# A change to a kernel

A Trainium2 kernel in Tile. Each change is traced through the code before it is run; then its result is given, and at the end why.

## The inputs

From the reference program:

~~~python
D_MODEL = 1024
BATCH = 1
SEQ = 512
DEPTH = 2
BLOCK = 128
EPS = 1e-6
HEAD_DIM = 64
SB_HEADS = 8
SW_HEADS = 8
SW_KV_HEADS = 2
SW_GROUP = SW_HEADS // SW_KV_HEADS
WINDOW = 128
SB_WIDTH = SB_HEADS * HEAD_DIM
SW_Q_WIDTH = SW_HEADS * HEAD_DIM
SW_KV_WIDTH = SW_KV_HEADS * HEAD_DIM
EVEN_SPLITS = [SB_WIDTH, SB_WIDTH, SB_WIDTH, SW_Q_WIDTH, SW_KV_WIDTH, SW_KV_WIDTH]
EVEN_IN_WIDTH = sum(EVEN_SPLITS)
EVEN_OUT_WIDTH = SB_WIDTH + SW_Q_WIDTH
REL_BUCKETS = 32
REL_MAX_DIST = 128
MLA_HEADS = 16
MLA_NOPE_DIM = 64
MLA_ROPE_DIM = 32
MLA_V_DIM = 64
MLA_Q_RANK = 384
MLA_KV_RANK = 256
MLA_DOWN_WIDTH = MLA_Q_RANK + MLA_KV_RANK + MLA_ROPE_DIM
ROPE_THETA = 10000.0
FFN_HIDDEN = -(-8 * D_MODEL // (3 * 256)) * 256
N_EVEN = (DEPTH + 1) // 2
N_ODD = DEPTH // 2
F32 = jnp.float32
DEPTH_2 = 1
MIX_DIM = D_MODEL
RWKV_HEADS = 8
RWKV_HEAD_DIM = 64
RWKV_DIM = RWKV_HEADS * RWKV_HEAD_DIM
LORA_W = 64
LORA_A = 64
LORA_G = 128
DIFF_HEADS = 4
DIFF_HEAD_DIM = 64
Q_BLOCK = 128
def setup_inputs(seed=0):
    out = dict(first_inputs(seed))
    for name, value in second_inputs(seed + 1).items():
        if name != "x":
            out[name + "_2"] = value
    return out
def setup_inputs(seed=0):
    import zlib
    import numpy as np
    out = dict(_drawn_inputs(seed))
    spreads = {}
    factors = {'even_sinks': 2.958,
     'mla_q_norm': 8.0,
     'mla_kv_norm': 7.014,
     'k_k_2': 8.0,
     'ln_x_b_2': 5.959,
     'lambda_q1_2': 4.301,
     'lambda_k1_2': 4.157,
     'lambda_q2_2': 5.789,
     'conv_b_2': 3.486}
    for name, (base, spread) in spreads.items():
        noise = np.random.default_rng([zlib.crc32(name.encode()), seed]).standard_normal(out[name].shape)
        drawn = base * np.exp(spread * noise) if base else spread * noise
        out[name] = __import__('jax').numpy.asarray(drawn.astype(out[name].dtype))
    for name, factor in factors.items():
        out[name] = (out[name] * factor).astype(out[name].dtype)
    return out
~~~

## The kernel

This version passes the check below. Parts that the changes do not touch are left out, as marked.

~~~python
import math
from contextlib import ExitStack
import numpy as np
import concourse.bass as bass
import concourse.tile as tile
from concourse import mybir
F32 = mybir.dt.float32
F32R = mybir.dt.float32r
I32 = mybir.dt.int32
AF = mybir.ActivationFunctionType
ALU = mybir.AluOpType
AX = mybir.AxisListType
# ... lines 13 to 26 left out
    def tile(self, shape, dtype, tag=None, name=None, bufs=None):
        self.n += 1
        return self.pools[(self.n - 1) % len(self.pools)].tile(shape, dtype, tag="p", name=name)
HALVES = slice(0, 256), slice(256, 512)
class Edge:
    def __init__(self, net):
        self.net, self.qs = net, [[], []]
        self.sums = net.pb[3].tile([128, S], F32, tag="p", name="sums")
# ... lines 35 to 45 left out
    def norm(self, i):
        net, nc, tt = self.net, self.net.nc, slice(2 * i, 2 * i + 2)
        n = len(self.qs[i])
        for j, q in enumerate(self.qs[i]):
            for t in (2 * i, 2 * i + 1):
                nc.tensor.matmul(self.sums[:, t:t + 1], q[:, t * 128:t * 128 + 128], net.ones[:, 0:1],
                                 start=j == 0 and t == 2 * i, stop=j == n - 1, skip_group_check=True)
        v = net.sm.tile([128, 2], F32, tag="v4", name="v4", bufs=4)
        nc.vector.tensor_scalar(out=v, in0=self.sums[:, tt], scalar1=1.0 / D, scalar2=1e-6, op0=ALU.mult, op1=ALU.add)
# ... lines 55 to 57 left out
    def spread(self, i):
        nc = self.net.nc
        ps = self.sums[:, 256:512]
        nc.tensor.matmul(ps, self.net.ones, self.dg[:, 2 * i:2 * i + 2, :].rearrange("p a b -> p (a b)"), start=True, stop=True)
        nc.scalar.copy(out=self.r[:, HALVES[i]], in_=ps)
class Net:
    def __init__(self, tc, A, stack, dbg=None):
# ... lines 65 to 67 left out
        self.wp = stack.enter_context(tc.tile_pool(name="wp", bufs=3))
        self.xp = stack.enter_context(tc.tile_pool(name="xp", bufs=1))
        self.sm = stack.enter_context(tc.tile_pool(name="sm", bufs=2))
        self.wk = stack.enter_context(tc.tile_pool(name="wk", bufs=2))
# ... lines 72 to 79 left out
        self.pb = [self.pool(stack, f"p{i}", n, PSUM) for i, n in enumerate((2, 3, 2, 1))]
    def banks(self, *ids):
        return Banks([self.pb[i] for i in ids])
    def load(self):
        nc, A = self.nc, self.A
        self.early = {}
        for k in range(NT):
            nc.sync.dma_start(out=self.x[k], in_=A["xT"][k])
            if k in (0, 2, 4):
                self.early[k // 2] = raw = self.wp.tile([128, 1024], F32, tag="raw", name="raw", bufs=3)
                nc.sync.dma_start(out=raw, in_=A["w_va"][k // 2])
        nc.sync.dma_start(out=self.ident, in_=A["ident"])
    def trig(self):
        nc = self.nc
        pos = self.xp.tile([128, S], I32, tag="xh0", name="posi")
# ... lines 95 to 117 left out
    def pool(self, stack, name, bufs=1, space=None):
        kw = {"reuse_waits": "tile"} if space is None else {"space": space}
        return stack.enter_context(self.tc.tile_pool(name=name, bufs=bufs, **kw))
    def chunk(self, ap, eng=None, raw=None, parts=None):
        nc, n = self.nc, ap.shape[-1]
        if raw is None:
            raw = self.wp.tile([128, 1024], F32, tag="raw", name="raw", bufs=3)
            nc.sync.dma_start(out=raw[:, :n], in_=ap)
        hi, lo = parts or [self.wp.tile([128, 1024], F32R, tag=n_, name=n_, bufs=2) for n_ in ("whi", "wlo")]
        nc.scalar.copy(out=hi[:, :n], in_=raw[:, :n])
# ... lines 128 to 157 left out
    def split(self, hi, lo, src, eng=None):
        self.nc.scalar.copy(out=hi, in_=src)
        (eng or self.nc.vector).tensor_sub(out=lo, in0=src, in1=f(hi))
    def prep(self, k, src, g, xh, xl, c=slice(0, S), tag="acc"):
        nc = self.nc
        src_, src, xh, xl = src, src[:, c], xh[:, c], xl[:, c]
        nc.scalar.activation(out=xh, in_=src, func=AF.Copy, scale=g)
        nc.vector.scalar_tensor_tensor(out=xl, in0=src, scalar=g, in1=f(xh), op0=ALU.mult, op1=ALU.subtract)
        self.squares(k, src_, c, tag)
    def rsqrt(self, v, shape, tag, tables=False):
# ... lines 168 to 171 left out
        if tables:
            nc.scalar.activation(out=t, in_=v, func=AF.Ln)
            nc.scalar.activation(out=y, in_=t, func=AF.Exp, scale=-0.5)
# ... lines 175 to 186 left out
    def bcast(self, psp, col, name, tag="r"):
# ... lines 188 to 195 left out
        nc.scalar.copy(out=r, in_=ps)
# ... lines 197 to 212 left out
    def even_attn(self):
        nc, A = self.nc, self.A
        with ExitStack() as st:
            pp = self.pool(st, "ea", 1)
            w2 = self.pool(st, "eaw", 2)
            pg, pz, pa, pv = [self.banks(i) for i in range(4)]
            self.load()
# ... lines 220 to 228 left out
            col, rbc = self.rms(pa, D, 1e-6, "rbc", "a")
# ... lines 230 to 233 left out
            for t in range(4):
                nc.scalar.activation(out=va[:, t, :], in_=pss[t], func=AF.Copy, scale=col[:, t:t + 1])
            R = slice(0, 64), slice(64, 128)
            def queries(wap, scale, tag):
# ... lines 238 to 240 left out
                nc.vector.scalar_tensor_tensor(out=qt, in0=psq, scalar=scale, in1=rbc, op0=ALU.mult, op1=ALU.mult)
                qq = [w2.tile([128, S], F32R, tag=f"{tag}q{e}", name="qq", bufs=EB[3] if tag == "b" else 2) for e in range(2)]
                ql = w2.tile([128, S], F32R, tag=tag + "l", name="ql", bufs=EB[tag == "b"])
                for e in range(2):
                    nc.scalar.copy(out=qq[e][R[e]], in_=qt[R[e]])
# ... lines 246 to 248 left out
            def keys(wap, pool, tag):
# ... lines 250 to 254 left out
                for e in range(2):
                    nc.scalar.copy(out=kk[e][R[e]], in_=kt[R[e]])
# ... lines 257 to 262 left out
            def sb_pair(p, qkt, es=""):
# ... lines 264 to 269 left out
                if es != "0":
                    outs[p] = pp.tile([128, S], F32, name=f"o{p}")
                    nc.scalar.copy(out=outs[p], in_=po)
            def sw_pair(p, q, es=""):
# ... lines 274 to 276 left out
                for e in [int(c) for c in es or "01"]:
                    self.sw_head(p + 4 * e, q[e], kb[e], vb, o, bias, (pa, "a"), (pz, "s") if p > 1 else (pa, "a"), w2)
# ... lines 279 to 290 left out
            nc.scalar.copy(out=vb, in_=pst)
            bias = self.sw_bias(pp, w2, pa)
# ... lines 293 to 308 left out
        return self.project_out([(pg, "g"), (pz, "s"), (pa, "a"), (pg, "g"), (pz, "s"), (pa, "a"), (pz, "s")], "w_outa", oh, ol, CUT[0])
    def sb_head(self, qk, tri, v, po, pz, w2):
# ... lines 311 to 315 left out
        for kb in (3, 2, 1, 0):
# ... lines 317 to 330 left out
            if kb == 3:
                parts, ws = (sp,), (tri_f, one_f)
            else:
# ... lines 334 to 337 left out
                parts, ws = (sh, sl), (tri_r, one_r)
            for part in parts:
# ... lines 340 to 343 left out
            later.append((kb, n, parts, ws[1]))
# ... lines 345 to 350 left out
    def sw_bias(self, pp, w2, pa):
# ... lines 352 to 359 left out
        ps = pa.tile([128, S], F32, tag="a", name="psbias")
# ... lines 361 to 369 left out
    def sw_head(self, h, q, k, vb, o, bias, pa, pb, w2):
        nc = self.nc
        za = pa[0].tile([128, S], F32, tag=pa[1], name="za")
        zb = pa[0].tile([128, S], F32, tag=pa[1], name="zb")
# ... lines 374 to 380 left out
        for n, z, a, b in blocks:
            nc.vector.tensor_tensor_reduce(out=s[:, a:a + b], in0=z, in1=bias[:, h, 256 - b:256], op0=ALU.add,
                                           op1=ALU.min, scale=1.0, scalar=BIG, accum_out=st[:, n:n + 1])
        nc.vector.tensor_scalar(out=st[:, 0:4], in0=st[:, 0:4], scalar1=self.nsink[:, h:h + 1], scalar2=None, op0=ALU.min)
        for n, z, a, b in blocks:
            nc.scalar.activation(out=s[:, a:a + b], in_=s[:, a:a + b], func=AF.Exp, scale=-1.0, bias=st[:, n:n + 1],
# ... lines 387 to 394 left out
        for lo, hi in ((0, 4), (4, 7)):
            pt = pb[0].tile([128, S], F32, tag=pb[1], name="pt")
            for i in range(lo, hi):
                nc.tensor.transpose(pt[:, (i - lo) * 128:(i - lo) * 128 + 128], s[:, where[i][2]:where[i][2] + 128], self.ident)
            eng = nc.vector.tensor_copy if lo else nc.scalar.copy
# ... lines 400 to 402 left out
        po = pb[0].tile([128, S], F32, tag=pb[1], name="pw")
# ... lines 404 to 407 left out
        nc.scalar.copy(out=o[r], in_=po[r])
    def project_out(self, banks, w, oh, ol, cut):
        v_, g_ = self.nc.vector, self.nc.gpsimd
# ... lines 411 to 415 left out
        with self.tc.tile_pool(name="po", bufs=1, side="right") as pw, self.tc.manual_schedule(engines={mybir.EngineType.PE}):
# ... lines 417 to 421 left out
            for i, c in enumerate(HALVES):
                for m in range(8):
                    p_, n_ = banks[(8 * i + m) % len(banks)]
                    ps = p_.tile([128, S], F32, tag=n_, name="pso")[:, 0:256]
                    if not i:
                        ws.append([pw.tile([128, n], F32R, name=f"w{j}{m}") for j in "hl"])
                        self.chunk(self.A[w][m][:, cut * 128:], g_ if m in PJL else None, None, ws[m])
# ... lines 429 to 442 left out
    def mla_attn(self):
        nc, A = self.nc, self.A
        with ExitStack() as st:
# ... lines 446 to 480 left out
            for half in range(2):
                hi, lo = self.chunk(A["w_mv"][half])
                for t in range(4):
# ... lines 484 to 488 left out
                    nc.scalar.activation(out=va[:, t, half * 512:half * 512 + 512], in_=ps, func=AF.Copy, scale=ckv[:, t:t + 1])
            psr = pg.tile([128, S], F32, tag="g", name="psr")
            nc.tensor.matmul(psr, sel, c, start=True, stop=True)
            for i in range(2):
                nc.scalar.copy(out=ke[0][i][64:128], in_=psr[64:128])
                nc.scalar.copy(out=ke[1][i][0:64], in_=psr[0:64])
# ... lines 495 to 525 left out
                    self.split(qp[0], qp[1], qt[:, 128:], nc.gpsimd if MQL[e] else None)
                    q.append((qt, *qp))
                po = pv.tile([128, S], F32, tag="o", name="po")
                for e in range(2):
                    c = slice((2 * p + e) * 64, (2 * p + e) * 64 + 64)
                    for b in range(4):
                        s, sm = self.scores(q[e], kt[e], b, mask, take, take)
                        n = 128 * b + 128
                        (nc.vector if b == 3 else nc.gpsimd).tensor_scalar(out=s[:, :n], in0=s[:, :n], scalar1=sm[:, 2:3], scalar2=None, op0=ALU.mult)
                        self.values(po[64 * e:64 * e + 64], lambda kb: va[:, kb, c], s, b, take, take)
                self.split(oh[p], ol[p], po)
        return self.project_out([(pg, "g"), (pt, "t"), (pg, "g"), (pz, "s"), (pt, "t"), (pz, "s")], "w_mo", oh, ol, CUT[1])
    def turns(self, where):
        n = dict.fromkeys(where, 0)
        def take(name, shape=[128, S], dtype=F32):
            p_, tag, bufs = where[name][n[name] % len(where[name])]
            n[name] += 1
            return p_.tile(shape, dtype, tag=tag, name=name, bufs=bufs)
        return take
    def scores(self, q, kt, b, table, ps, w2, total=None):
        nc = self.nc
        n = 128 * b + 128
        z = ps("z")
        s = w2("s")
        st = self.sm.tile([128, 4], F32, tag="smst", name="smst", bufs=4)
        if b and isinstance(q, tuple):
            c = slice(b * 128 - 128, b * 128)
            self.mm3(z[:, :n], q[1][:, c], q[2][:, c], kt[1][:, 0:n], kt[2][:, 0:n], True, True)
        else:
            if isinstance(q, tuple):
                q, kt = q[0], kt[0]
            nc.tensor.matmul(z[:, :n], q[:, b * 128:b * 128 + 128], kt[:, 0:n], start=True, stop=True)
        nc.vector.tensor_tensor_reduce(out=s[:, :n], in0=z[:, :n], in1=table[:, 512 - n:512], op0=ALU.add, op1=ALU.min,
                                       scale=1.0, scalar=3.0e38, accum_out=st[:, 0:1])
        nc.scalar.activation(out=s[:, :n], in_=s[:, :n], func=AF.Exp, scale=-1.0, bias=st[:, 0:1],
                             accum_out=st[:, 1:2] if total is None else total)
        if total is None:
            nc.vector.reciprocal(out=st[:, 2:3], in_=st[:, 1:2])
        return s, st
    def values(self, po, v, s, b, pt, w2):
        self.weighted(po, v, self.turned(s, b, pt, w2), b)
    def turned(self, s, b, pt, w2):
        nc = self.nc
        n = 128 * b + 128
        t = pt("t")
        for kb in range(b + 1):
            c = slice(kb * 128, kb * 128 + 128)
            nc.tensor.transpose(t[:, c], s[:, c], self.ident)
        w = w2("w")
        (nc.scalar.copy if b % 2 else nc.vector.tensor_copy)(out=w[:, :n], in_=t[:, :n])
        return w
    def weighted(self, po, v, w, b):
        nc = self.nc
        for kb in range(b + 1):
            nc.tensor.matmul(po[:, b * 128:b * 128 + 128], v(kb), w[:, kb * 128:kb * 128 + 128], start=kb == 0, stop=kb == b)
    def parts4(self, t, piece, eng=None):
        T = [], []
        for i in range(2):
            hi, lo = piece(), piece()
            self.split(hi, lo, t[:, 2 * i:2 * i + 2, :], eng)
            T[0].append(hi)
            T[1].append(lo)
        return T
    def product(self, ps, w, t, start):
        for j in range(2):
            c = ps[:, 256 * j:256 * j + 256]
            for k in range(4):
                o = 512 * j + 128 * k
                (wh, wl), (th, tl) = [p[:, o:o + 128] for p in w], [p[k // 2][:, k % 2, :] for p in t]
                first = start and j == 0 and k == 0
                for n, (l, r) in enumerate(((wh, th), (wh, tl), (wl, th))):
                    self.nc.tensor.matmul(c, l, r, start=first and n == 0, stop=k == 3 and n == 2, skip_group_check=True)
    def sevenths(self, w, npairs, T, pool, w2, banks, place, done, at, after):
        nc = self.nc
        v_, g_, s_ = nc.vector, nc.gpsimd, nc.scalar
        two = lambda t: t.rearrange("p (a b) -> p a b", a=2)
        raws = self.turns({"r": [(self.wp, "raw", 3)] * 3 + [(pool, "raw", RAWS)] * RAWS,
                           "h": [(self.wp, "whi", 2)] * 2 + [(pool, "whi", 1)] * W3,
                           "l": [(self.wp, "wlo", 2)] * 2 + [(pool, "wlo", 1)] * W3})
        def load(p, b):
# ... lines 606 to 611 stand in the diff
            return hi, lo
        ahead = []
        def first(a11):
            p1 = banks.tile([128, S], F32, name="p1")
            self.product(p1, parts(a11), T[0], True)
            s1 = w2.tile([128, S], F32, tag="s1", name="s1", bufs=AHEAD + 1)
            s_.copy(out=s1, in_=p1)
            return p1, s1
        for p in range(AHEAD):
            ahead.append(first(load(p, 0)))
            at(p)
        for p in range(AHEAD):
            self.product(ahead[p][0], parts(load(p, 1), g_ if p in APL else None), T[1], False)
            at(AHEAD + p)
        yield
# ... lines 627 to 663 stand in the diff
    def ffn(self, i, edge):
        nc, A = self.nc, self.A
        v_, g_ = nc.vector, nc.gpsimd
        with ExitStack() as st:
            pp = self.pool(st, "ff", 1)
            w2 = self.pool(st, "ffw", 2)
            pw = st.enter_context(self.tc.tile_pool(name="ffr", bufs=1, side="right"))
            pg = self.banks(*FFB[i])
            place = lambda n: pp.tile([128, 4, 256], F32R if n != "y" else F32, tag="a", name=n, bufs=2 * ROUND + 2)
            own = iter([(pp, f"t{j}") for j in range(12)] + [(self.xp, f"x{n}{k}") for k in range(8) for n in "hl"])
            def piece():
                p_, tag = next(own)
                return p_.tile([128, 2, 256], F32R, tag=tag, name="t")
            y = [place("y") for _ in range(4)]
            def scaled(q):
                c = HALVES[q // 2]
                for k in range(4):
                    kk = k + 4 * (q % 2)
                    g = self.col(f"ffn_norm{i}", kk)
                    if q in YP:
                        nc.scalar.activation(out=y[q][:, k, :], in_=self.x[kk][:, c], func=AF.Copy, scale=g)
                        g_.tensor_tensor(out=y[q][:, k, :], in0=y[q][:, k, :], in1=edge.r[:, c], op=ALU.mult)
                    else:
                        v_.scalar_tensor_tensor(out=y[q][:, k, :], in0=self.x[kk][:, c], scalar=g, in1=edge.r[:, c], op0=ALU.mult, op1=ALU.mult)
            T = []
            with self.tc.high_priority(HP):
                for q in range(2):
                    scaled(q)
                    T.append(self.parts4(y[q], piece, g_ if q in TPL else None))
# ... lines 693 to 704 stand in the diff
                T.append(self.parts4(t4, piece, g_ if 6 in TPL else None))
            def at(n):
                if n == ATN[0]:
                    edge.norm(1)
                if n == ATN[1]:
                    edge.spread(1)
            parts = {}
            hs, cs = {}, {}
            def places(p):
                cs[p] = c = w2.tile([128, 3, 2, 256], F32, tag="c", name="c", bufs=1)
                return [c[:, q] for q in range(3)]
            def done(p, q, ps):
                if q == 0:
                    hs[p] = w2.tile([128, 4, 256], F32, tag="h", name="h", bufs=1)
                    gate, up, r, eng = ps[:, 0:256], ps[:, 256:512], 0, v_
                elif p == NF // 2 - 1:
                    gate, up, r, eng = cs[p][:, q - 1, 0, :], cs[p][:, q - 1, 1, :], q, v_
                elif q == 2:
                    gate, up, r, eng = cs[p][:, :, 0, :], cs[p][:, :, 1, :], slice(1, 4), g_
                else:
                    return
                h = hs[p][:, r, :]
                nc.scalar.activation(out=h, in_=gate, func=AF.Silu)
                eng.tensor_tensor(out=h, in0=h, in1=up, op=ALU.mult)
                if p not in parts:
                    parts[p] = place("ah"), place("al")
                if p == NF // 2 - 1:
                    self.split(parts[p][0][:, r, :], parts[p][1][:, r, :], h)
                elif q == 2:
                    self.split(*parts[p], hs[p])
            def down(a, b, ahead=0):
                flat = lambda t, e: t[:, 2 * e:2 * e + 2, :].rearrange("p a b -> p (a b)")
                w = A[f"w_dn{i}"]
                jobs = []
                for m in range(8):
                    ps = pg.tile([128, S], F32, tag="g", name="pd")
                    jobs.append((m, ps, self.chunk(w[m][:, 256 * a:256 * b])))
                    def part(ps, wm, p):
                        for e in range(2):
                            c = slice(256 * (p - a) + 128 * e, 256 * (p - a) + 128 * e + 128)
                            self.mm3(ps, wm[0][:, c], wm[1][:, c], flat(parts[p][0], e), flat(parts[p][1], e),
                                     p == a and e == 0, p == b - 1 and e == 1)
                    for p in range(a, b - 1):
                        part(ps, jobs[-1][2], p)
                    if m < ahead - 1:
                        continue
                    for m_, ps, wm in jobs:
                        part(ps, wm, b - 1)
                        v_.tensor_tensor(out=self.x[m_], in0=self.x[m_], in1=ps, op=ALU.add)
                    jobs = []
            n = 0
            with self.tc.manual_schedule(engines={mybir.EngineType.PE}):
                steps = self.sevenths(A[f"w_gu{i}"], NF // 2, T, pw, w2, pg, places, done, at, edge.last.ins)
                next(steps)
            rest()
            for p, _ in enumerate(steps):
                if p and p % ROUND == 0:
                    down(p - ROUND, p)
                    n = p
            if i == 0:
                self.trig()
            if not i or FAST[1]:
                self.tables()
            down(n, NF // 2, 2)
    def squares(self, k, src, c=slice(0, S), tag="acc"):
        nc = self.nc
        if k == 0:
            if c.start == 0:
                self.acc = self.sm.tile([128, S], F32, tag=tag, name="acc", bufs=1)
            nc.scalar.activation(out=self.acc[:, c], in_=src[:, c], func=AF.Square)
        else:
            t = self.wk.tile([128, S], F32, tag="sqt", name="sqt")[:, c]
            nc.scalar.activation(out=t, in_=src[:, c], func=AF.Square)
            return nc.gpsimd.tensor_add(out=self.acc[:, c], in0=self.acc[:, c], in1=t)
    def bridge(self, psp):
        nc = self.nc
        gg = self.sm.tile([128, 8], F32, name="gg", bufs=1)
        nc.vector.tensor_tensor(out=gg, in0=self.col("final_norm", 0, 8), in1=self.col("ln_pre", 0, 8), op=ALU.mult)
        xh = [self.xp.tile([128, S], F32R, tag=f"xh{k}", name=f"xh{k}") for k in range(NT)]
        xl = [self.xp.tile([128, S], F32R, tag=f"xl{k}", name=f"xl{k}") for k in range(NT)]
        acc2 = self.sm.tile([128, S], F32, tag="rq", name="acc2", bufs=1)
        for k in range(NT):
            self.prep(k, self.x[k], gg[:, k:k + 1], xh[k], xl[k])
            gf = self.col("final_norm", k)
            if k == 0:
                nc.scalar.activation(out=acc2, in_=self.x[k], func=AF.Square, scale=gf)
            else:
                t = self.wk.tile([128, S], F32, tag="sqt", name="sqt")
                nc.scalar.activation(out=t, in_=self.x[k], func=AF.Square, scale=gf)
                nc.gpsimd.tensor_add(out=acc2, in0=acc2, in1=t)
        got = {}
        def norms():
# ... lines 797 to 800 left out
            rf = got["rf"] = self.rsqrt(vf, [128, 4], "rf", FAST[1])
# ... lines 802 to 807 left out
        def keep(ks):
            if ks[0] == 0:
                got["b"] = self.bcast(psp, got["rf"], "rkv")
                self.hsp = self.A["scratch"].tile([NT, 128, S], F32, tag="hsp", name="hsp", bufs=1)
            for k in ks:
                nc.scalar.activation(out=self.x[k], in_=self.x[k], func=AF.Copy, scale=self.col("final_norm", k))
                nc.gpsimd.tensor_tensor(out=self.x[k], in0=self.x[k], in1=got["b"], op=ALU.mult)
# ... lines 815 to 828 left out
    def sigmoid(self, out, ps, bias, pool=None):
        nc = self.nc
        nc.scalar.activation(out=out, in_=ps, func=AF.Tanh, scale=0.5, bias=bias)
        (pool or nc.gpsimd).tensor_scalar(out=out, in0=out, scalar1=0.5, scalar2=0.5, op0=ALU.mult, op1=ALU.add)
    def block2_attn(self):
        nc, A = self.nc, self.A
        v_, g_, s_, t_ = nc.vector, nc.gpsimd, nc.scalar, nc.tensor
        with ExitStack() as st:
# ... lines 837 to 860 left out
            pb = [pp.tile([128, S + 1], F32, tag=f"pb{i}", name=f"pb{i}") for i in range(2)]
            e2 = [pp.tile([128, 8, 65], F32, tag=f"e2{i}", name=f"e2{i}") for i in range(2)]
            for i in range(2):
                g_.memset(pb[i][:, 0:1], 0.0)
                g_.memset(e2[i][:, :, 0:1], 1.0)
# ... lines 866 to 881 left out
            def shift(m, out, ps):
                b = pb[m % 2]
                v_.tensor_tensor(out=b[:, 1:], in0=ps, in1=rbc, op=ALU.mult)
                s_.activation(out=out, in_=b[:, 1:], func=AF.Copy, scale=omm[:, m:m + 1])
# ... lines 886 to 889 left out
            def decays(t):
# ... lines 891 to 902 left out
                s_.activation(out=E2[:, :, 1:65], in_=sw.rearrange("p (c t) -> p c t", t=64), func=AF.Exp, scale=-DECAY)
                s_.activation(out=sw, in_=sw, func=AF.Exp, scale=DECAY)
                v_.tensor_copy(out=dcs[:, t, :], in_=E2[:, :, 64])
            def project(t, name, m, mid=None, bufs=2):
                T[t][name] = w2.tile([128, S], F32, tag=name, name=name, bufs=bufs)
                shifted(m + t, T[t][name], g_ if name in WP else None, mid)
            def norm1(t):
                d = T[t]
                kk = d["kk"] = w2.tile([128, S], F32, tag="kk", name="kk")
                s_.activation(out=kk, in_=d["k"], func=AF.Square, scale=self.col("k_k", t))
# ... lines 913 to 919 left out
                s_.copy(out=rnb, in_=rn.rearrange("p (b e) -> p b e", e=2).unsqueeze(3).to_broadcast([128, 4, 2, 64]))
            def norm2(t):
# ... lines 922 to 931 left out
                g_.tensor_scalar(out=aa, in0=aa, scalar1=self.col("k_a", t), scalar2=oka[:, t:t + 1], op0=ALU.mult, op1=ALU.add)
# ... lines 933 to 940 left out
                g_.tensor_tensor(out=r, in0=r, in1=k, op=ALU.mult)
# ... lines 942 to 945 left out
                for x in range(2):
                    g_.tensor_tensor(out=bh[:, :, 1 - x, :], in0=B4[:, :, x, :], in1=dc[:, :, x, :], op=ALU.mult)
                g_.tensor_tensor(out=kh, in0=K, in1=dc, op=ALU.mult)
# ... lines 949 to 951 left out
            def turn(t, name):
# ... lines 953 to 959 left out
                if name == "v":
                    s_.copy(out=vt[:, :, c], in_=pt)
                    return
                for x in range(2):
                    h0 = slice(64 * (x ^ (name == "bh")), 64 * (x ^ (name == "bh")) + 64)
                    s_.copy(out=bkt[h0, x::2, c], in_=pt[h0])
# ... lines 966 to 975 left out
            def within(t, ii):
                for i in ii:
# ... lines 978 to 986 left out
                    for b in range(2):
                        u = slice(64 - 64 * par + 32 * b, 96 - 64 * par + 32 * b)
                        src = l_[u, :, 64 - 64 * par + 32 * b:96 - 64 * par + 32 * b]
                        if b:
                            g_.tensor_scalar(out=G[u, 2 * t + e::8, :], in0=src, scalar1=1.0, scalar2=None, op0=ALU.mult)
                        else:
                            s_.copy(out=G[u, 2 * t + e::8, :], in_=src)
# ... lines 994 to 1004 left out
            def diff_v(half):
                pss = [p_.tile([128, 2, 256], F32, tag=n_, name="psdv") for p_, n_ in ((pz, "s"), (ptp, "t"))]
                for c in range(2):
                    hi, lo = self.chunk(A["w_dv"][2 * half + c], g_)
# ... lines 1009 to 1017 left out
                for t in range(4):
                    s_.activation(out=dv[:, t, half * 256:half * 256 + 256], in_=pss[t // 2][:, t % 2, :], func=AF.Copy, scale=rc[:, t:t + 1])
# ... lines 1020 to 1033 left out
            with self.tc.manual_schedule(engines={mybir.EngineType.PE}):
# ... lines 1035 to 1043 left out
                s_.activation(out=wa[0:64], in_=wa[0:64], func=AF.Tanh)
# ... lines 1045 to 1064 left out
                for i in range(4, 8):
                    diff_qk(i, g_)
# ... lines 1067 to 1073 left out
            g_.tensor_scalar(out=zero.rearrange("p (a b) -> p a b", a=4), in0=self.ident.unsqueeze(1).to_broadcast([128, 4, 128]),
# ... lines 1075 to 1078 left out
            def rest():
# ... lines 1080 to 1083 left out
                for i in range(2):
                    S2.append(self.xp.tile([128, 4, 2, 64], F32, tag=f"xh{i}", name=f"S{i}"))
                    g_.memset(S2[i], 0.0)
# ... lines 1087 to 1098 left out
            def chunk_in(c):
# ... lines 1100 to 1106 left out
                s_.copy(out=uv2[V, c % 2, :], in_=vt[V, cp, :])
            def chunk_out(c):
# ... lines 1109 to 1112 left out
                s_.copy(out=y2[V, cp % 2, :], in_=banks[c][V])
                if par:
                    bv, y = yv(bv2, cp), yv(y2, cp)
                    g_.tensor_tensor(out=bv, in0=vt[:, cp, :].rearrange("p (h v) -> p h v", v=64),
                                     in1=bon[:, cp, :].unsqueeze(2).to_broadcast([128, 8, 64]), op=ALU.mult)
                    g_.tensor_tensor(out=y, in0=y, in1=bv, op=ALU.add)
                    self.group_norm(y)
            def norm_out(cp):
# ... lines 1121 to 1123 left out
                for t in range(4):
                    s_.activation(out=yr[t][:, cp * 128:cp * 128 + 128], in_=pt[:, t, :], func=AF.Identity,
                                  scale=self.col("ln_x_w", t), bias=self.col("ln_x_b", t))
# ... lines 1127 to 1133 left out
            with self.tc.manual_schedule(engines={mybir.EngineType.PE}):
# ... lines 1135 to 1137 left out
                for t in range(4):
                    for _, lo, hi in half:
                        g_.memset(TT[t][hi, :, :, 0:32], 0.0)
                        v_.tensor_copy(out=TT[t][lo, :, :, 0:32], in_=tT[lo, :, 2 * t:2 * t + 2, :])
                        s_.copy(out=TT[t][hi, :, :, 32:64], in_=tT[hi, :, 2 * t:2 * t + 2, :])
# ... lines 1143 to 1149 left out
                for hh in range(2):
                    ps = ((pg, pv)[hh]).tile([128, 4, 4, 32], F32, tag="go"[hh], name="psi")
                    corner(ps, hh, 2, lambda o, par, cp, h: t_.matmul(o, lm(par, cp, h)[half[par][1], half[par][0] + 32:half[par][0] + 64],
                                                                      tN[half[par][1], cp, h, :], start=True, stop=True),
                           lambda par, p: (s_.copy if par else v_.tensor_copy)(out=pm[half[par][2], :, 4 * hh:4 * hh + 4, :], in_=p))
                fill(VF[0], values1)
                for hh in range(2):
                    ps = pc.tile([128, 4, 4, 32], F32, tag="c", name="psi2")
                    corner(ps, hh, 1, lambda o, par, cp, h: t_.matmul(o, pm[half[par][2], cp, h, :], tT[half[par][2], cp, h, :], start=True, stop=True),
                           lambda par, p: [(s_.copy if par else v_.tensor_copy)(out=TT[2 * hh + i][half[par][1], :, :, 32:64], in_=p[:, :, 2 * i:2 * i + 2, :])
# ... lines 1160 to 1162 left out
                for c in range(8):
# ... lines 1164 to 1175 left out
                    for g in range(2):
# ... lines 1177 to 1179 left out
                        (s_.copy if g else v_.tensor_copy)(out=uv[U, 256 * g:256 * g + 256], in_=pu[U])
# ... lines 1181 to 1185 left out
                    if c < 7:
# ... lines 1187 to 1189 left out
                        for e in range(2):
# ... lines 1191 to 1193 left out
                            else:
                                old = S2[c % 2][E[e], :, e, :]
                                g_.tensor_tensor(out=new, in0=old, in1=dcs[E[e], :, c:c + 1].to_broadcast([64, 4, 64]), op=ALU.mult)
# ... lines 1197 to 1211 left out
            for t in range(4):
# ... lines 1213 to 1215 left out
                self.split(mh[t], ml[t], yr[t], g_ if t in SPL else v_)
# ... lines 1217 to 1234 left out
            def product(m, ps):
                for i, (k, (hi, lo)) in enumerate(sorted(enumerate(weights(m)), key=lambda k: KORD.index(k[0]))):
                    self.mm3(ps, hi, lo, mh[k], ml[k], i == 0, i == 7)
            first, ws = [], []
            def early():
                dvt = pp.tile([128, 2, 1024], F32R, tag="dv", name="wk")
                own = [None, None, [pp.tile([128, 1056], F32R, tag=f"bk{i}", name="wk")[:, 0:1024] for i in (2, 3)], (dvt[:, 0, :], dvt[:, 1, :])]
                ws.extend(self.chunk(A["w_gu2"][m], None, None, own[m]) for m in range(NFIRST))
            def after(i, mid):
# ... lines 1244 to 1252 left out
            self.post(self.take, product, mh, ml, "ln_post", lambda m: mo[m // 2][:, m % 2, :], 2, weights,
                      lambda k, c: self.prep(k, self.x[k], self.col("ln_ffn_pre", k), xh[k], xl[k], c, "rkv"), early, after)
        return xh, xl, first
    def post(self, take, product, yh, yl, gname, spare, nh, kept, then, early=lambda: None, after=lambda i, mid: mid()):
# ... lines 1257 to 1259 left out
        for m in range(8 - nh):
            ps = take("o")
            product(m, ps)
            q = self.wk.tile([128, S], F32, tag="sqt", name="sqt") if m else self.sm.tile([128, S], F32, tag="acc", name="acc", bufs=1)
            nc.scalar.activation(out=q, in_=ps, func=AF.Square)
            nc.scalar.activation(out=mo[m], in_=ps, func=AF.Copy, scale=self.col(gname, m))
# ... lines 1266 to 1271 left out
        sums = take("n")
# ... lines 1273 to 1275 left out
        def spread(i):
            ps = take("o")[:, 0:256]
            nc.tensor.matmul(ps, self.ones, dg[:, 2 * i:2 * i + 2, :].rearrange("p a b -> p (a b)"), start=True, stop=True)
            nc.scalar.copy(out=r[:, halves[i]], in_=ps)
        def half(i, at={}):
            c, qs, n = halves[i], [sq], 0
            for m, w in zip(range(8 - nh, 8), ws):
# ... lines 1283 to 1290 left out
                nc.scalar.activation(out=mo[m][:, c], in_=ps, func=AF.Copy, scale=self.col(gname, m))
                qs.append(q)
            return qs
        def norm(i, qs):
            tt = slice(2 * i, 2 * i + 2)
            for j, q in enumerate(qs):
                for t in (2 * i, 2 * i + 1):
                    nc.tensor.matmul(sums[:, t:t + 1], q[:, t * 128:t * 128 + 128], self.ones[:, 0:1],
                                     start=j == 0 and t == 2 * i, stop=j == nh, skip_group_check=True)
            v = self.sm.tile([128, 2], F32, tag="v4", name="v4", bufs=4)
            nc.vector.tensor_scalar(out=v, in0=sums[:, tt], scalar1=1.0 / D, scalar2=1e-6, op0=ALU.mult, op1=ALU.add)
# ... lines 1302 to 1309 left out
        with self.tc.manual_schedule(engines={mybir.EngineType.PE}):
# ... lines 1311 to 1314 left out
            after(0, lambda: spread(1))
            update(halves[1])
            after(1, lambda: None)
    def lam(self, w2, c8):
# ... lines 1319 to 1322 left out
        for i in range(2):
            t = self.wk.tile([128, S], F32, tag="sqt", name="lamt")
            nc.vector.tensor_tensor_reduce(out=t[:, 0:64], in0=lv[:, 128 * i:128 * i + 64], in1=lv[:, 128 * i + 64:128 * i + 128],
                                           op0=ALU.mult, op1=ALU.add, scale=1.0, scalar=0.0, accum_out=d[:, i:i + 1])
# ... lines 1327 to 1330 left out
    def inverse32(self, pp, G):
        v_ = self.nc.vector
        two = lambda t: (t[:, 0:1024].rearrange("p (a b) -> p a b", b=32),
                         t.rearrange("p (d q) -> p d q", d=2)[:, :, 0:512].rearrange("p d (a b) -> p d a b", b=32))
        L, Ld = two(pp.tile([128, 1056], F32, tag="bk0", name="Lb"))
        X, Xd = two(pp.tile([128, 1056], F32, tag="bk1", name="Xb"))
# ... lines 1337 to 1374 left out
    def diff_heads(self, dq, dk, dv, dist2, lam, take, pt, done):
        nc = self.nc
        n4 = [(h, b) for h in range(4) for b in BORD[h]]
        sc, ws, po, sums, late = {}, {}, {}, {}, []
        halves = slice(0, 64), slice(64, 128)
        def scale(h):
            nc.gpsimd.tensor_scalar(out=dist2[h % 2], in0=dist2[(h + 1) % 2], scalar1=0.25, scalar2=None, op0=ALU.mult)
        def squares(h):
            e = self.sm.tile([128, 4], F32, tag="deps", name="deps")
            nc.vector.scalar_tensor_tensor(out=e, in0=sums[h], scalar=1e-5 / (1.0 - LAM_INIT) ** 2, in1=sums[h], op0=ALU.mult, op1=ALU.mult)
# ... lines 1385 to 1391 left out
        for i in range(16 + LAG[1]):
            if i < 16:
                h, b = n4[i]
                n = 128 * b + 128
                if i % 4 == 0:
                    sums[h] = self.sm.tile([128, 4], F32, tag="dsum", name="dsum")
                sb = sums[h][:, b:b + 1]
                (s0, _), (s1, a1) = [self.scores(dq[h][r], dk[h][r], b, dist2[h % 2], take, take, sb if r.start == 0 else None) for r in halves]
                nc.vector.scalar_tensor_tensor(out=a1[:, 3:4], in0=a1[:, 2:3], scalar=lam, in1=sb, op0=ALU.mult, op1=ALU.mult)
                nc.vector.scalar_tensor_tensor(out=s0[:, :n], in0=s1[:, :n], scalar=a1[:, 3:4], in1=s0[:, :n], op0=ALU.mult, op1=ALU.subtract)
                sc[i] = s0
                if i % 4 == 3 and h < 3:
                    scale(h + 1)
# ... lines 1405 to 1410 left out
            if j >= 0:
# ... lines 1412 to 1415 left out
                if j % 4 == 3:
                    self.acc = self.sm.tile([128, S], F32, tag="acc", name="osq", bufs=1)
                    nc.scalar.activation(out=self.acc, in_=po[h], func=AF.Square)
                    nc.scalar.activation(out=dq[h], in_=po[h], func=AF.Copy, scale=-1.0)
# ... lines 1420 to 1427 left out
    def conv_ffn(self, xh, xl, first, out):
        nc, A = self.nc, self.A
        with ExitStack() as st:
# ... lines 1431 to 1435 left out
            pb = [pp.tile([128, S + 2], F32, name=f"pb{i}") for i in range(3)]
# ... lines 1437 to 1439 left out
            for b in pb:
                nc.gpsimd.memset(b[:, 0:2], 0.0)
            n = 0
            for k in range(NF):
                y = []
                for j in range(2):
# ... lines 1446 to 1451 left out
                    b = pb[n % 3]
# ... lines 1453 to 1455 left out
                    nc.scalar.activation(out=t, in_=b[:, 2:], func=AF.Identity, scale=cw(2, m), bias=cw(3, m))
# ... lines 1457 to 1464 left out
            def kept(m):
                w, at = [], 0
                for i, (a, b) in enumerate(cuts):
                    if i == 2:
                        hi, lo = self.chunk(A["w_dn2"][m][:, a:b])
                        parts = [(hi, lo, b - a)]
                    else:
                        raw = self.wp.tile([128, 1024], F32, tag="raw", name="raw", bufs=3)
                        nc.sync.dma_start(out=raw[:, :b - a], in_=A["w_dn2"][m][:, a:b])
                        parts = []
                        for j in range(2):
# ... lines 1476 to 1478 left out
                            parts.append((hi, lo, n))
                    w += [(hi[:, j:j + 128], lo[:, j:j + 128]) for hi, lo, n in parts for j in range(0, n, 128)]
# ... lines 1481 to 1500 left out
def tiles(w, cols=None):
# ... lines 1502 to 1511 left out
    I = {k: np.asarray(v) for k, v in I.items()}
# ... lines 1513 to 1548 left out
    vec("rot_c", np.where(cosrow, np.float32(math.pi / 2), 0.0).astype(np.float32))
    vec("mla_q_norm", I["mla_q_norm"][0])
    vec("mla_kv_norm", I["mla_kv_norm"][0])
    wd = I["mla_w_down"][0]
    r32 = np.arange(32)
    sw = (r32 + 16) % 32
    o["w_mdn"] = tiles(wd[:, np.concatenate([384 + np.arange(256), 640 + np.concatenate([r32, sw, r32, sw]), np.arange(384)])])
    uq = I["mla_w_uq"][0]
    n64 = np.arange(64)
    rot = np.concatenate([64 + r32, 64 + sw])
    idx = np.concatenate([96 * h + (np.concatenate([n64, rot]) if h % 2 == 0 else np.concatenate([rot, n64])) for h in range(16)])
    o["w_mq"] = np.ascontiguousarray(tiles(uq[:, idx]).reshape(8, 2, 128, 384).transpose(0, 2, 1, 3).reshape(8, 128, 768))
    ukv = I["mla_w_ukv"][0]
    hk = np.concatenate([128 * h + n64 for h in range(16)])
    o["w_mk"] = np.ascontiguousarray(tiles(ukv[:, hk]).reshape(2, 4, 128, 256).transpose(0, 2, 1, 3).reshape(2, 128, 1024))
    wv = ukv[:, hk + 64]
    o["w_mv"] = np.concatenate([ktiles(wv[:, :512], 2), ktiles(wv[:, 512:], 2)])
    o["w_mo"] = tiles(I["mla_w_o"][0])
    for i in range(2):
        o[f"w_gu{i}"] = pairs(I["ffn_w_gate"][i], I["ffn_w_up"][i])
        o[f"w_dn{i}"] = tiles(I["ffn_w_down"][i])
    i = np.arange(128)
    vec("final_norm", I["final_norm"])
    vec("ln_pre", I["ln_attn_pre_2"][0])
    R = 512
    ocol = np.concatenate([3 * R + np.arange(256)] + [np.arange(R) + R * i for i in range(3)])
    dcol = []
    for h in range(4):
        dcol += [1792 + 128 * h + i, 1792 + 512 + 128 * h + i]
    w2_ = I["w_in_2"][0]
    o["w_in2"] = tiles(w2_[:, np.concatenate([ocol] + dcol)])
    o["w_dv"] = np.concatenate([ktiles(w2_[:, 2816:3072], 4), ktiles(w2_[:, 3072:], 4)])
    vec("mu", I["mu_shift_2"][0][ocol])
    o["w_lora"] = np.concatenate([I["w_decay_up_2"][0], I["w_iclr_up_2"][0]])
    o["w_gup"] = I["w_gate_up_2"][0]
    vec("w_decay0", I["w_decay0_2"][0])
    vec("w_iclr0", I["w_iclr0_2"][0])
    vec("k_k", I["k_k_2"][0])
    vec("k_a", I["k_a_2"][0])
    vec("r_k", I["r_k_2"][0].reshape(512))
    vec("ln_x_w", I["ln_x_w_2"][0])
    vec("ln_x_b", I["ln_x_b_2"][0])
    o["lam"] = np.concatenate([I[f"lambda_{n}_2"][0] for n in ("q1", "k1", "q2", "k2")])
    vec("subln", I["diff_subln_2"][0])
    o["w_out2"] = tiles(I["w_out_2"][0])
    vec("ln_post", I["ln_attn_post_2"][0])
    vec("ln_ffn_pre", I["ln_ffn_pre_2"][0])
    gu = np.empty((2 * NF, 128, 1024), w.dtype)
    gu[0::2], gu[1::2] = tiles(I["w_up_2"][0][:, :FF]), tiles(I["w_up_2"][0][:, FF:])
    o["w_gu2"] = gu
    inter = np.concatenate([np.arange(128) + 128 * (k + NF * j) for k in range(NF) for j in range(2)])
    cc = [I["conv_w_2"][0][j] for j in range(3)] + [I["conv_b_2"][0]]
    o["cconv"] = np.ascontiguousarray(np.concatenate([c[inter].reshape(2 * NF, 128).T for c in cc], axis=1))
    o["w_dn2"] = tiles(I["w_down_2"][0])
    vec("ln_ffn_post", I["ln_ffn_post_2"][0])
    vec("headsel", np.concatenate([(i < 64), (i >= 64)]).astype(np.float32))
    o["cv"] = np.ascontiguousarray(np.concatenate(cols, axis=1))
    o.update(constants())
    return o
def constants():
    c = {}
    q, k = np.arange(128)[:, None], np.arange(512)[None, :]
    d = (q + 384 - k).astype(np.float32)
    c["dist"] = np.where(d >= 0, d / 4, np.float32(1e33)).astype(np.float32)
    c["scanmask"] = (np.arange(512) % 64 != 0).astype(np.float32)
    ss, tt = np.arange(128)[:, None] % 64, np.arange(128)[None, :]
    c["lmask"] = np.stack([np.where(tt < 64, ss <= tt, ss < tt - 64), np.where(tt < 64, ss < tt, ss <= tt - 64)], axis=1).astype(np.float32)
    c["cmask"] = np.where(k > 384 + q, BIG, 0.0).astype(np.float32)
    i = np.arange(128)
    c["ropesel"] = ((i[:, None] % 32 == i[None, :] % 32) & (i[:, None] < 64)).astype(np.float32)
    c["ident"] = np.eye(128, dtype=np.float32)
    j, k = np.arange(128)[:, None], np.arange(128)[None, :]
    c["tri"] = np.concatenate([-(j >= k).astype(np.float32), -np.ones((128, 128), np.float32)], axis=1)
    i = np.arange(384)
    rel = 255 - i
    valid = (rel >= 0) & (rel < 128)
    r0 = np.maximum(rel, 1).astype(np.float32)
    large = 16 + (np.log(r0 / np.float32(16)) / np.float32(math.log(8)) * np.float32(16)).astype(np.int32)
    bucket = np.where(rel < 16, np.maximum(rel, 0), np.minimum(large, 31))
    c["onehot"] = ((np.arange(32)[:, None] == bucket[None, :]) & valid[None, :]).astype(np.float32)
# ... lines 1629 to 1635 stand in the diff
HP = 100
EDGE = 1
TPL = (4,)
AHEAD = 3
PJL = ()
PJN = (1, 3)
ATN = (0, 1)
ROUND = 3
EB = (2, 2, 1, 1, 7)
VF = (3, 2, 2, 2)
WARM = (13,)[0]
MG = (1, 0, 2, 3, 3)
PLACES = (0, 0, 1, 1, 0, 0)
FFB = ((0, 0, 1, 1, 1, 2, 2), (0, 0, 1, 1, 1, 2, 2))
NAT = (3, 9, 2)
NFIRST = (4,)[0]
OORD = (0, 1, 5, 6, 2, 3, 4)
KORD = (4, 5, 6, 0, 1, 2, 3, 7)
TAIL = (1,)
U = (0, 1, 2, 3)
V = (3, 2, 1, 0)
BORD = (U, U, U, U)
MKL = (1, 1)
MQL = (1, 1)
ORD = 'k1 b1 s0 k2 q1 k3 s1 q2 b2 b3 q3 s2 s3'
DONE = [4, 0, 1, 5, 2, 3, 6, 7]
ON_DVE = (11, 15)
SPL = (2, 3)
FILLS = (2, 2, 1, 6, 6, 0, 0)
LAG = (2, 3)
WP = ()
SLOTS = [["", "", "", "", "decays", "norm1 next keep:0123"],
         ["late keep:45", "turn:v keep:67", "", "within:0 within:1 norm1", "turn:bh bonus", "turn:kh within:2 within:3 next"],
         ["late", "turn:v", "", "within:0 within:1", "within:2 within:3 bonus", "turn:bh turn:kh"]]
CUT = (5, 5)
NEWT = 1
FAST = (0, 0, 0, 1)
POOL = (1, 3, 5, 7)
def build(tc, A, out):
    with ExitStack() as st:
        A["scratch"] = st.enter_context(tc.tile_pool(name="scratch", bufs=2, space=DRAM))
        net = Net(tc, A, st)
        net.ffn(0, net.even_attn())
        net.ffn(1, net.mla_attn())
        net.conv_ffn(*net.block2_attn(), out)
def kernel(**inputs):
    import concourse.bacc as bacc
    from concourse.bass_utils import run_bass_kernel_spmd
    nc = bacc.Bacc("TRN2", target_bir_lowering=False, num_devices=1)
    arrays = layout(inputs)
    A = {n: nc.dram_tensor(n, a.shape, mybir.dt.from_np(a.dtype), kind="ExternalInput").ap() for n, a in arrays.items()}
    out = nc.dram_tensor("outT", (NT, 128, S), F32, kind="ExternalOutput").ap()
    with tile.TileContext(nc, schedule_with_timeline_sim=True) as tc:
        build(tc, A, out)
    r = run_bass_kernel_spmd(nc, [arrays], core_ids=[0])
    return np.ascontiguousarray(r.results[0]["outT"].reshape(D, S).T).reshape(1, S, D)
~~~

## The check

Each version is built for the chip and then run in the instruction-level simulator with its race detector on. The run must end, and the outputs must be finite and agree with the reference within bounds. A version can fail by a data race, a semaphore race, a deadlock, NaN or inf, wrong values, a read of memory that it has not written, or a refusal by the build. The simulator fills memory that was never written with NaN and refuses most reads of bytes that still belong to an earlier tile. Tile gives a tile its slot at its first write; tiles of one tag take their slots in the order in which the code first writes them, while other ready work may be reordered; a deadlock over slots is found when the kernel is built.

## Change 1, to the kernel above

~~~diff
--- before.py
+++ after.py
@@ -606,6 +606,13 @@
             raw = raws("r", [128, 1024], F32)
             nc.sync.dma_start(out=raw, in_=w[p, b])
             return raw
+        def fetch(p):
+            own = [load(p, b) for b in (0, 1)] if p >= AHEAD else [None, None]
+            p1, p2, p4, p3 = [load(p, b) for b in (2, 0, 1, 2)]
+            with self.tc.issue_after(after):
+                for out, term in ((p1, w[p, 3]), (p2, p1), (p3, w[p, 0]), (p4, p2)):
+                    g_.dma_start(out=out, in_=term, accum_op=ALU.add)
+            return own + [p1, p2, p4, p3, load(p, 3)]
         def parts(t, eng=None):
             hi, lo = raws("h", [128, 1024], F32R), raws("l", [128, 1024], F32R)
             self.split(hi, lo, t, eng)
@@ -627,37 +634,31 @@
         B11, B21, T1, T2, B22, T3, T4 = T
         last = lambda: None
         for p in range(npairs):
-            a11, a12, a21, a22 = [load(p, b) for b in range(4)]
-            sums = [pool.tile([128, 1024], F32, tag=f"s{i}", name="s") for i in range(2)]
-            with self.tc.issue_after(after):
-                g_.tensor_add(out=sums[0], in0=a21, in1=a22)
-                g_.tensor_sub(out=sums[1], in0=sums[0], in1=a11)
+            a11, a12, p1_, p2_, p4_, p3_, a22 = fetch(p)
             p1, s1 = ahead[p] if p < AHEAD else first(a11)
             last()
             if p >= AHEAD:
                 self.product(p1, parts(a12), B21, False)
-            g_.tensor_sub(out=a21, in0=a11, in1=a21)
-            g_.tensor_sub(out=a12, in0=a12, in1=sums[1])
             done(p, 0, p1)
             c = place(p)
             m5 = w2.tile([128, S], F32, tag="m5", name="m5", bufs=1)
             u = w2.tile([128, S], F32, tag="u", name="u", bufs=1)
             pb = banks.tile([128, S], F32, name="pb")
-            self.product(pb, parts(sums[0]), T1, True)
-            s_.copy(out=m5, in_=pb)
+            self.product(pb, parts(p1_), T1, True)
+            s_.activation(out=m5, in_=pb, func=AF.Copy, scale=-1.0)
             pa = banks.tile([128, S], F32, name="pa")
-            self.product(pa, parts(sums[1]), T2, True)
-            v_.tensor_tensor(out=u, in0=s1, in1=pa, op=ALU.add)
-            self.product(pb, parts(a12), B22, False)
+            self.product(pa, parts(p2_), T2, True)
+            v_.tensor_tensor(out=u, in0=s1, in1=pa, op=ALU.subtract)
+            self.product(pb, parts(p4_), B22, False)
             v_.tensor_tensor(out=c[0], in0=two(u), in1=two(pb), op=ALU.add)
             done(p, 1, None)
-            self.product(pa, parts(a21), T3, False)
-            v_.tensor_tensor(out=c[2], in0=two(s1), in1=two(pa), op=ALU.add)
+            self.product(pa, parts(p3_), T3, False)
+            v_.tensor_tensor(out=c[2], in0=two(pa), in1=two(s1), op=ALU.subtract)
             g_.tensor_tensor(out=c[2], in0=c[2], in1=two(m5), op=ALU.add)
             done(p, 3, None)
             def last(p=p, a22=a22, pa=pa, s1=s1, c=c):
                 self.product(pa, parts(a22), T4, False)
-                v_.tensor_tensor(out=c[1], in0=two(s1), in1=two(pa), op=ALU.add)
+                v_.tensor_tensor(out=c[1], in0=two(pa), in1=two(s1), op=ALU.subtract)
                 done(p, 2, None)
             yield
         last()
@@ -693,12 +694,12 @@
             def rest():
                 t1, t2, t3, t4 = [place("y") for _ in range(4)]
                 scaled(2)
-                v_.tensor_sub(out=t1, in0=y[2], in1=y[0])
+                v_.tensor_sub(out=t1, in0=y[0], in1=y[2])
                 T.append(self.parts4(t1, piece, g_ if 2 in TPL else None))
                 scaled(3)
-                v_.tensor_sub(out=t2, in0=y[3], in1=t1)
+                v_.tensor_add(out=t2, in0=y[3], in1=t1)
                 T.append(self.parts4(t2, piece, g_ if 3 in TPL else None))
-                g_.tensor_sub(out=t3, in0=y[3], in1=y[2])
+                g_.tensor_sub(out=t3, in0=y[2], in1=y[3])
                 T.append(self.parts4(y[3], piece, g_ if 4 in TPL else None))
                 T.append(self.parts4(t3, piece, g_ if 5 in TPL else None))
                 g_.tensor_sub(out=t4, in0=y[1], in1=t2)
@@ -1629,7 +1630,7 @@
     c["maskrow"] = np.where(valid, 0.0, BIG).astype(np.float32)
     return c
 W3 = 1
-RAWS = 4
+RAWS = 6
 PJW = 3
 APL = ()
 YP = ()
~~~

### Trace

1. The diff in order.
 - `fetch(p)` is new. It makes 5 or 7 loads through `raws("r")`, plus four Pool DMAs with `accum_op=ALU.add`.
 - The loop body loses the tags `s0` and `s1` and the four `g_` sums. It takes seven tiles from `fetch`, and `m5`, `u`, `c[2]` and `c[1]` change sign.
 - In `rest`, `t1` and `t3` change sign and `t2` becomes an add.
 - `RAWS` goes from 4 to 6.

2. Unpacking. For p >= 3, `own` has 2 entries and the return appends p1, p2, p4, p3 and `load(p, 3)`, giving 7. For p < 3, `own` is `[None, None]`, again 7. The receiving line is `a11, a12, p1_, p2_, p4_, p3_, a22`, in the same order. For p < 3 `a11` would be used only by `first(a11)`, which is bypassed by `ahead[p] if p < AHEAD`, and `a12` only under `if p >= AHEAD`. No None is touched.

3. What do the tiles hold? `[load(p, b) for b in (2, 0, 1, 2)]` gives p1=a21, p2=a11, p4=a12, p3=a21. The accumulates then make p1=a21+a22, p2=a11+a21+a22, p3=a21+a11 and p4=a12+a11+a21+a22, since p4 adds p2 after p2 has been finished. The old code had S2=a21+a22-a11, S3=a11-a21 and S4=a12-S2. The signs differ, so the product must be worked again.

4. The B side: y0=B11, y1=B21, y2=B12, y3=B22. New t1=B11-B12, t2=B22+B11-B12, t3=B12-B22, t4=B21-t2. The order `B11, B21, T1, T2, B22, T3, T4` agrees with the appends (t1, t2, y[3], t3, t4).

5. Is c[0] still C12=a11·B12+a12·B22? It is s1 - p2·t2 + p1·t1 + p4·B22.
 - The a11 terms: B11-(B22+B11-B12)+B22 = B12.
 - The a12 term: B22.
 - The a21 and a22 terms: -(B22+B11-B12)+(B11-B12)+B22 = 0.
 So c[0] is right.

6. c[2] should be C22=a21·B12+a22·B22. It is p2·t2 + p3·t3 - s1 + m5, with m5=-p1·t1 from `scale=-1.0`.
 - a11: t2+t3-B11 = B22+B11-B12+B12-B22-B11 = 0.
 - a21: t2+t3-t1 = B11-(B11-B12) = B12.
 - a22: t2-t1 = B22.
 Right. c[1] is p2·t2+p3·t3+a22·t4-s1: a11 gives 0, a21 gives B11, a22 gives t2+t4=B21. That is C21. m5 is read from `pb` before p4's product adds to it, as the code order and the tile dependency require. The algebra closes; magnitudes of the four-term sum are as before.

7. Operands. `v_.tensor_tensor(out=u, in0=s1, in1=pa, ...)` has one PSUM input, and so do the two subtracts with `two(pa)` and SBUF `s1`. The ScalarE Copy reads PSUM and writes SBUF. The remaining `g_` add reads only `c[2]` and `m5`, both SBUF. The Trainium skill's DMA page ties accumulation during DMA to the GpSimd queue, where these are issued; all sides are fp32 [128, 1024], so no cast occurs. Neither source nor destination is PSUM.

8. Are the accumulates ordered? The DMA page warns that an accumulate's read-modify-write can lose other writes, and that one queue does not order two DMAs. Here each destination is loaded by `nc.sync.dma_start` and then written by one accumulate: a WAW pair that Tile tracks and gates by semaphore. p2's accumulate reads p1 (RAW on a tile), and p4's reads p2 (RAW). `w[p, 3]` and `w[p, 0]` are inputs nobody writes. Each `parts` read follows the accumulate of its tile in the code. Nor does the slot's next load overtake a DMA that reads p1, because the release depends on all accessors. No destination is accumulated into twice. The ordering closes through tile dependencies rather than queue order.

9. `issue_after(after)` adds a no-sync edge on the engine of `edge.last.ins`. The lines that set `edge.last` are left out. The block formerly held two Pool adds and now holds Pool DMAs; `edge` was complete before `sevenths` was called, so the edge goes backward only.

10. Space. Tags `s0` and `s1` gave 2 × 4096 bytes per partition in `pool` (bufs=1). RAWS adds 2 × 4096 bytes to the same pool's `raw`. The growth is 0.

11. Slots. The cycle is 3 in `wp` and then 6 in `pool`, so tile index mod 9 in 0..2 means `wp`. The prologue takes 0..5. p=0 takes 6..10, p=1 takes 11..15, p=2 takes 16..20, p=3 takes 21..27, then 7 a trip to p=10 (NF=22, 11 pairs) at 70..76. The question: does `fetch(p)` ever need a slot held by a22(p-1), which is freed only in `last()` afterwards?
 - p=1: a22(0) is 10, in `wp`; 11 is the only `wp` load. Enough.
 - p=2: a22(1)=15 in `pool`, new 16, 17 there; `wp` takes 18..20 after 9, 10 and 11 are done.
 - p=3: 21..26 fill `pool`, whose old tiles 12..17 are all consumed by p=2's end (15 in p=2's `last()`). 27 goes to `wp`, with only 20 still held.
 - p=4: 28, 29 in `wp` beside a22(3)=27: three of three. 30..34 in `pool`.
 - p=7: 49..53 in `pool` beside a22(6)=48: six of six. 54, 55 in `wp`.
 - p=8: 56 in `wp` beside 55; 57..62 in `pool`, all earlier ones freed.
 - p=10: `pool` holds 69, 70, 71, 75, 76; `wp` takes 72..74 after 63..65.
 Every trip fits.

12. `down` between trips also takes `wp` `raw` through `chunk`. After p=3 a22=27 sits in `wp`, leaving two slots. Each chunk's raw is freed by its split, so eight chunks pass through two slots, given that the scheduler allocates from the free pool. After p=6 and p=9, a22 is 48 (mod 9 = 3) and 69 (mod 9 = 6), both in `pool`. Strict rotation would have trouble after p=3, but the passing code's a22(3) was index 21 mod 7 = 0, also in `wp`, across the same eight chunks; rotation would have blocked it as well, so the slots are not strictly rotated.

13. Pool queue cycle? accum(p) waits on loads(p), which wait on splits and accumulates of tiles up to p-1, except a22(p-1). None of those needs a Pool instruction coded after accum(p). c(p-1)'s release does need `done(p-1, 2)`, which sits after accum(p), yet accum(p) does not need c. No cycle appears. The `whi` and `wlo` order is unchanged, seven splits per pair.

14. Live `place` tiles: four y and t1..t4 make 8 of `2 * ROUND + 2` = 8, as before. y[0], newly read by t1 in place of its old subtraction order, was already an operand there. Each y is written by `scaled` before use.

15. Forecast: no fault was found. The riskiest new access is `(p2, p1)` followed by `(p4, p2)`, DMAs chained through SBUF in the same queue. It is closed by Tile's semaphore between the write of a tile and its next reader. The tight counts are p=4 (three of three) and p=7 (six of six), both of which fit. What remains is builder behaviour for accumulating DMAs, not visible in the lines. The version is expected to pass.

Verdict before the run: it passes the check (chance of passing: 82 in 100).

### Result

The version passed the check. It also gave the right result on a Trainium2 chip.

## Why change 1 passed

A near version deadlocked:

~~~text
DeadlockException: Deadlock detected!
Tile posi_5796 (needed by I-5797, InstDMACopy from kernel.py::95) is waiting for a slot of tag 'xh0' of pool 'xp' (bufs=1); all of that tag's slots are held by t_2710.
Tile raw_5327 (needed by I-5328, InstDMACopy from kernel.py::125) is waiting for a slot of tag 'raw' (without tag= or offset=, a tile's tag is its name) of pool 'wp' (bufs=3); all of that tag's slots are held by r_5282, r_5284, r_5286.
Tile h_5696 (needed by I-5698, InstTensorCopy from kernel.py::159) is waiting for a slot of tag 'whi' of pool 'ffr' (bufs=1); all of that tag's slots are held by h_5598.
[cut]
~~~

From that version to this one:

~~~diff
--- before.py
+++ after.py
@@ -634,7 +634,6 @@
         B11, B21, T1, T2, B22, T3, T4 = T
         last = lambda: None
-        got = fetch(0)
         for p in range(npairs):
-            a11, a12, p1_, p2_, p4_, p3_, a22 = got
+            a11, a12, p1_, p2_, p4_, p3_, a22 = fetch(p)
             p1, s1 = ahead[p] if p < AHEAD else first(a11)
             last()
@@ -654,6 +653,4 @@
             v_.tensor_tensor(out=c[0], in0=two(u), in1=two(pb), op=ALU.add)
             done(p, 1, None)
-            if p + 1 < npairs:
-                got = fetch(p + 1)
             self.product(pa, parts(p3_), T3, False)
             v_.tensor_tensor(out=c[2], in0=two(pa), in1=two(s1), op=ALU.subtract)
~~~

The easiest break was `fetch` and `down` sharing the three `raw` slots of `wp`. Here `a11, a12, p1_, p2_, p4_, p3_, a22 = fetch(p)` opens each trip, so at `yield` only `a22` is still unconsumed. After trip 3 it is load 27, in `wp`, leaving two slots for the chunks. After trips 6 and 9 it is loads 48 and 69, both in `ffr`.

The near version ran `got = fetch(p + 1)` before the yield. The message shows `raw_5327` waiting while `r_5282, r_5284, r_5286` hold all three slots. By count these are likely loads 72, 73 and 74 of trip 10, fetched before `down(6, 9)`. Their consumers are coded after `down`. In the `h` rotation, trip 10's `a11` split takes a `wp` slot, queued behind the chunks' own `whi` tiles. Its `a12` takes the only `ffr` slot, likely `h_5598`, and its product follows that of `a11`. So `p4`, likely `h_5696`, cannot be split and free its raw. `posi_5796` waits behind this on `t_2710`, a likely consequence.

Two rules decide it: the check says that tiles of one tag are first written in code order, and Tile releases a slot only after all accessors of its tile, which is why the message lists the slots as still held. The chip also gave the right result.

The trace in hindsight. Steps 11 and 12 decided it: `fetch(p)` fits, and `down` finds two free `wp` slots after trip 3 and three after trips 6 and 9. Step 9 is false in "`edge` was complete before `sevenths` was called": `at(0)` and `at(1)`, called inside `sevenths`, run `edge.norm(1)` and `edge.spread(1)`. Only the instruction in `edge.last` has to exist at the call, since `edge.last.ins` is an argument. Where it is set is left out. Step 15 named the chained DMAs as the riskiest access, while the near version shows that fetch placement was the thin margin. The pass settles the doubt about accumulating DMAs for the build, the simulator and that chip run.

To carry over. When loads are regrouped into one fetch over slots shared with another routine, count the tiles still unread at each point where that routine runs, and check that those whose consumers are queued behind it leave it a free slot.
